# A change to a kernel

A Trainium2 kernel in Tile. Each change is traced through the code before it is run; then its result is given, and at the end why.

## The inputs

From the reference program:

~~~python
D_MODEL = 1024
BATCH = 1
SEQ = 512
DEPTH = 2
N_EVEN = (DEPTH + 1) // 2
N_ODD = DEPTH // 2
MIX_W = D_MODEL
A_WIDTH = MIX_W // 2
A_GROUPS = 8
A_GDIM = A_WIDTH // A_GROUPS
CHUNK = 128
B_WIDTH = MIX_W // 2
B_HEADS = 8
B_HDIM = B_WIDTH // B_HEADS
QBLOCK = 128
C_HEADS = 4
C_V = MIX_W // C_HEADS
C_QK = C_V // 2
C_CHUNK = 128
CONV_W = 4
D_FF = 4 * D_MODEL
EV_IN = 2 * A_WIDTH + 3 * B_WIDTH
OD_IN = 2 * C_HEADS * C_QK + 2 * C_HEADS * C_V + 2 * C_HEADS
EPS = 1e-6
kernel_name = 'hybrid_gmlp_stickbreak_mlstm_trunk'
_drawn_inputs = setup_inputs
def setup_inputs(seed: int = 0) -> dict:
    key = jax.random.key(seed)
    ks = jax.random.split(key, 24)
    nrm = lambda k, shape, s: jax.random.normal(k, shape, jnp.float32) * s
    gain = lambda k, shape: 1.0 + 0.05 * jax.random.normal(k, shape, jnp.float32)
    f_base = jnp.linspace(3.0, 6.0, C_HEADS, dtype=jnp.float32)
    return {
        'x': nrm(ks[0], (BATCH, SEQ, D_MODEL), 1.0),
        'mix_norm_g': gain(ks[1], (DEPTH, D_MODEL)),
        'mlp_norm_g': gain(ks[2], (DEPTH, D_MODEL)),
        'mlp_w1': nrm(ks[3], (DEPTH, D_MODEL, D_FF), D_MODEL ** -0.5),
        'mlp_w2': nrm(ks[4], (DEPTH, D_FF, D_MODEL), D_FF ** -0.5),
        'ev_w_in': nrm(ks[5], (N_EVEN, D_MODEL, EV_IN), D_MODEL ** -0.5),
        'ev_w_out': nrm(ks[6], (N_EVEN, MIX_W, D_MODEL), MIX_W ** -0.5),
        'sg_ln_g': gain(ks[7], (N_EVEN, A_WIDTH)),
        'sg_ln_b': nrm(ks[8], (N_EVEN, A_WIDTH), 0.02),
        'sg_w': nrm(ks[9], (N_EVEN, A_GROUPS, CHUNK, CHUNK), CHUNK ** -0.5),
        'sg_b': 1.0 + nrm(ks[10], (N_EVEN, A_GROUPS, CHUNK), 0.1),
        'sb_q_norm_g': gain(ks[11], (N_EVEN, B_HDIM)),
        'sb_k_norm_g': gain(ks[12], (N_EVEN, B_HDIM)),
        'od_w_in': nrm(ks[13], (N_ODD, D_MODEL, OD_IN), D_MODEL ** -0.5),
        'od_conv_w': nrm(ks[14], (N_ODD, CONV_W, 2 * C_HEADS * C_QK), CONV_W ** -0.5),
        'od_conv_b': nrm(ks[15], (N_ODD, 2 * C_HEADS * C_QK), 0.02),
        'od_i_b': nrm(ks[16], (N_ODD, C_HEADS), 0.1),
        'od_f_b': f_base[None, :] + nrm(ks[17], (N_ODD, C_HEADS), 0.1),
        'od_out_norm_g': gain(ks[18], (N_ODD, MIX_W)),
        'od_w_out': nrm(ks[19], (N_ODD, MIX_W, D_MODEL), MIX_W ** -0.5),
    }
def setup_inputs(seed=0):
    import zlib
    import numpy as np
    out = dict(_drawn_inputs(seed))
    spreads = {}
    factors = {'sg_ln_g': 3.794,
     'sg_ln_b': 8.0,
     'sb_q_norm_g': 5.829,
     'sb_k_norm_g': 6.418,
     'od_conv_b': 8.0,
     'od_i_b': 64.0,
     'od_out_norm_g': 3.77}
    for name, (base, spread) in spreads.items():
        noise = np.random.default_rng([zlib.crc32(name.encode()), seed]).standard_normal(out[name].shape)
        drawn = base * np.exp(spread * noise) if base else spread * noise
        out[name] = jnp.asarray(drawn.astype(out[name].dtype))
    for name, factor in factors.items():
        out[name] = (out[name] * factor).astype(out[name].dtype)
    return out
~~~

## The kernel

This version passes the check below.

~~~python
import itertools
from contextlib import ExitStack
import numpy as np
import concourse.bacc as bacc
import concourse.bass as bass
import concourse.tile as tile
from concourse import mybir
from concourse.bass_utils import run_bass_kernel_spmd
from concourse.masks import make_identity
F32 = mybir.dt.float32
F32R = mybir.dt.float32r
BF16 = mybir.dt.bfloat16
AF = mybir.ActivationFunctionType
ALU = mybir.AluOpType
AX = mybir.AxisListType
P = 128
T = 512
NT = 4
D = 1024
KT = 8
EPS = 1e-6
NEG = -1e30
PC = {}
_o = 0
for _n, _w in (("mixg0", 8), ("qng", 1), ("kng", 1),
               ("ong", 8), ("convw", 32), ("convb", 8), ("sgb", 8)):
    PC[_n] = (_o, _o + _w)
    _o += _w
PCOLS = _o
def _col(v):
    return np.ascontiguousarray(v.reshape(-1, P).T)
def prepare(i):
    f = lambda n: np.asarray(i[n])
    x = f("x")[0]
    hu = []
    def act_cols(w, c0, width):
        per = 1024 // width
        t = w[:, c0:c0 + width].reshape(KT // per, per, P, width)
        for a in range(KT // per):
            hu.append(t[a].transpose(1, 0, 2).reshape(P, 1024))
    def stat_cols(w, c0):
        hu.append(w[:, c0:c0 + P].reshape(KT, P, P).transpose(1, 0, 2).reshape(P, 1024))
    def rows(w):
        for a in range(w.shape[0] // P):
            hu.append(w[a * P:(a + 1) * P])
    def mlp(l):
        w1, w2 = f("mlp_w1")[l], f("mlp_w2")[l]
        for g in range(8):
            for ft in range(4):
                stat_cols(w1, (4 * g + ft) * P)
            rows(w2[g * 512:(g + 1) * 512])
    ew, ow = f("ev_w_in")[0], f("od_w_in")[0]
    for c0 in (512, 0, 1536, 1024, 2048):
        act_cols(ew, c0, 512)
    rows(f("ev_w_out")[0])
    mlp(0)
    for h in range(4):
        if h != 1:
            act_cols(ow, 1024 + 256 * max(h, 1), 256)
        act_cols(ow, 2048 + 256 * h, 256)
        stat_cols(ow, 128 * h)
        stat_cols(ow, 512 + 128 * h)
    rows(f("od_w_out")[0])
    mlp(1)
    par = np.zeros((P, PCOLS), np.float32)
    def put(n, a):
        par[:a.shape[0], PC[n][0]:PC[n][1]] = a
    put("mixg0", _col(f("mix_norm_g")[0]))
    put("qng", np.tile(f("sb_q_norm_g")[0], 2)[:, None])
    put("kng", np.tile(f("sb_k_norm_g")[0], 2)[:, None])
    put("ong", _col(f("od_out_norm_g")[0]))
    put("convw", f("od_conv_w")[0].reshape(4, 8, P).transpose(2, 1, 0).reshape(P, 32))
    put("convb", _col(f("od_conv_b")[0]))
    put("sgb", f("sg_b")[0].T)
    v0 = np.concatenate([ow[:, 1024:1280], ow[:, 3072:3080]], 1)
    v0 = v0.reshape(2, 4, P, 264).transpose(0, 2, 1, 3).reshape(2, P, 1056)
    gains = [f("mlp_norm_g")[0], f("mix_norm_g")[1], f("mlp_norm_g")[1]]
    grow = np.stack([np.broadcast_to(g, (P, D)) for g in gains])
    gbias = np.broadcast_to(np.concatenate([f("od_i_b")[0], f("od_f_b")[0]]), (P, 8))
    sgw = f("sg_w")[0].transpose(2, 0, 1).reshape(P, 8 * P)
    lngb = np.stack([np.broadcast_to(f("sg_ln_g")[0], (P, 512)), np.broadcast_to(f("sg_ln_b")[0], (P, 512))], 1)
    s = np.arange(P)
    cm = np.zeros((P, 3 * P), np.float32)
    cm[:, 0:P] = np.where(s[None, :] < s[:, None], 0.0, NEG)
    cm[:, P:2 * P] = np.where(s[None, :] >= s[:, None], 0.0, NEG)
    cm[:, 2 * P:3 * P] = (s[None, :] >= s[:, None])
    return {
        "x": np.ascontiguousarray(x.reshape(NT, P, D)),
        "xT": np.ascontiguousarray(x.T.reshape(KT, P, NT, P).transpose(2, 1, 0, 3)),
        "wall": np.stack(hu),
        "par": par, "wv0": np.ascontiguousarray(v0), "grow": np.ascontiguousarray(grow), "gbias": np.ascontiguousarray(gbias), "sgw": np.ascontiguousarray(sgw), "lngb": np.ascontiguousarray(lngb), "cm": cm,
    }
def program(tc, I, O, dbg=None):
    nc = tc.nc
    with ExitStack() as ctx:
        _program(ctx, tc, nc, I, O, dbg or {})
def _program(ctx, tc, nc, I, O, dbg):
    pool = lambda n, b=1: ctx.enter_context(tc.tile_pool(name=n, bufs=b))
    act, dve, pe, gp = nc.scalar, nc.vector, nc.tensor, nc.gpsimd
    f = lambda t: t.bitcast(F32)
    const = pool("const")
    wpool = pool("w")
    xpool = pool("x")
    st = pool("st", 2)
    ps = ctx.enter_context(tc.tile_pool(name="ps", bufs=1, space=bass.MemoryType.PSUM))
    NB = {"A": 2, "B": 3, "C": 2, "O": 1}
    cnt = [0]
    def bank(tag, dt=F32):
        cnt[0] += 1
        return ps.tile([P, 512], dt, name=f"ps{tag}{cnt[0]}", tag=f"ps{tag}", bufs=NB[tag])
    def sm(w, name, bufs=4):
        cnt[0] += 1
        return st.tile([P, w], F32, name=f"{name}{cnt[0]}", tag=name, bufs=bufs)
    wall = I["wall"]
    n_hu = wall.shape[0] + 2
    V0 = 20 + 8 + 64
    wq = []
    LA = 6
    def w_fetch():
        i = len(wq)
        if i < 4:
            raw = ld.tile([P, 1024], F32, name=f"wr{i}", tag="wr0", bufs=4)
        else:
            raw = wpool.tile([P, 1056], F32, name=f"wr{i}", tag="wr", bufs=2)
        hi = wpool.tile([P, 1056], F32R, name=f"wh{i}", tag="wh", bufs=6)
        lo = wpool.tile([P, 1056], F32R, name=f"wl{i}", tag="wl", bufs=6)
        n = 1056 if 0 <= i - V0 < 2 else 1024
        src = I["wv0"][i - V0] if n == 1056 else wall[i if i < V0 else i - 2]
        nc.sync.dma_start(out=raw[:, :n], in_=src)
        act.activation(hi[:, :n], raw[:, :n], AF.Copy)
        dve.tensor_tensor(lo[:, :n], raw[:, :n], f(hi[:, :n]), op=ALU.subtract)
        wq.append((hi, lo))
    wpos = [0]
    def w_take(n):
        a = wpos[0]
        wpos[0] += n
        while len(wq) < min(n_hu, wpos[0] + LA):
            w_fetch()
        return wq[a:a + n]
    par = const.tile([P, PCOLS], F32, name="par")
    nc.sync.dma_start(out=par, in_=I["par"])
    pc = lambda n, k=0, w=1: par[:, PC[n][0] + k:PC[n][0] + k + w]
    xhi = xpool.tile([P, KT, T], F32R, name="xhi")
    xlo = xpool.tile([P, KT, T], F32R, name="xlo")
    xs = [xpool.tile([P, D], F32, name=f"xres{t}") for t in range(NT)]
    r1 = [None] * NT
    r2 = [None] * NT
    er2 = [None] * NT
    def tts(t):
        return slice(t * P, (t + 1) * P)
    def stats(t, want):
        a = sm(2, "ssq")
        for hf in range(2):
            j = junk.tile([P, 512], F32, name=f"jk{cnt[0]}_{hf}", tag="jk", bufs=1)
            act.activation(j, xs[t][:, hf * 512:(hf + 1) * 512], AF.Square, accum_out=a[:, hf:hf + 1])
        ms = sm(1, "ms")
        dve.tensor_tensor(ms, a[:, 0:1], a[:, 1:2], op=ALU.add)
        me = sm(1, "me")
        dve.tensor_scalar(me, ms, 1.0 / D, EPS, op0=ALU.mult, op1=ALU.add)
        if want == "r2":
            r = sm(1, "r2")
            dve.reciprocal(r, me)
            r2[t] = r
        else:
            r = sm(1, "r1")
            gp.tensor_tensor(r, me, nhalf[:, 0:1], op=ALU.pow)
            r1[t] = r
            if want == "r1e":
                e = sm(1, "er2")
                dve.tensor_scalar(e, me, EPS, None, op0=ALU.mult)
                er2[t] = e
    def split_scaled(dhi, dlo, src, g):
        act.activation(dhi, src, AF.Copy, scale=g)
        dve.scalar_tensor_tensor(dlo, src, g, f(dhi), op0=ALU.mult, op1=ALU.subtract)
    def split(dhi, dlo, src):
        act.activation(dhi, src, AF.Copy)
        dve.tensor_tensor(dlo, src, f(dhi), op=ALU.subtract)
    def x_transpose(t, tr, gb):
        for q in range(2):
            c = slice(q * 512, (q + 1) * 512)
            xg = tr.tile([P, 512], F32, name=f"xg{cnt[0]}", tag="xg", bufs=2)
            gp.tensor_tensor(xg, xs[t][:, c], gb[:, c], op=ALU.mult)
            b = bank("B")
            for k in range(4):
                pe.transpose(b[:, k * P:(k + 1) * P], xg[:, k * P:(k + 1) * P], ident)
            split(xhi[:, 4 * q:4 * q + 4, tts(t)], xlo[:, 4 * q:4 * q + 4, tts(t)], b.rearrange("p (k t) -> p k t", k=4))
    def mm3(out, lh, ll, rh, rl, first, last):
        pe.matmul(out, lhsT=lh, rhs=rh, start=first, stop=False)
        pe.matmul(out, lhsT=lh, rhs=rl, start=False, stop=False)
        pe.matmul(out, lhsT=ll, rhs=rh, start=False, stop=last)
    junk = pool("junk")
    nhalf = const.tile([P, 8], F32, name="nhalf")
    dve.memset(nhalf, -0.5)
    warm = sm(8, "warm")
    act.activation(warm, nhalf, AF.Gelu_apprx_tanh)
    g3 = pc("mixg0", 0, KT).unsqueeze(2).to_broadcast([P, KT, P])
    with tc.tile_pool(name="ld", bufs=1) as ld:
        xr = [ld.tile([P, KT, P], F32, name=f"xTr{t}") for t in range(NT)]
        def x_load(t, k0, k1, eng):
            v = xr[t][:, k0:k1]
            nc.sync.dma_start(out=v, in_=I["xT"][t][:, k0:k1])
            eng.tensor_tensor(v, v, g3[:, k0:k1], op=ALU.mult)
            split(xhi[:, k0:k1, tts(t)], xlo[:, k0:k1, tts(t)], v)
        x_load(0, 0, 2, dve)
        w_fetch()
        x_load(0, 2, KT, dve)
        w_fetch()
        w_fetch()
        w_fetch()
        for t in range(1, NT):
            x_load(t, 0, KT, gp)
        for t in range(NT):
            nc.sync.dma_start(out=xs[t], in_=I["x"][t])
            stats(t, "r1e")
    ident = const.tile([P, P], F32, name="ident")
    make_identity(nc, ident)
    identb = const.tile([P, P], BF16, name="identb")
    dve.tensor_copy(identb, ident)
    maskb = const.tile([P, P], BF16, name="maskb")
    tags = itertools.cycle("AAO")
    def act_chunk(hus, per, width, evac, tags=tags):
        for t in range(NT):
            b = bank(next(tags))
            for kt in range(KT):
                hi, lo = hus[kt // per]
                o = (kt % per) * width
                mm3(b[:, :width], xhi[:, kt, tts(t)], xlo[:, kt, tts(t)], hi[:, o:o + width], lo[:, o:o + width],
                    kt == 0, kt == KT - 1)
            evac(t, b[:, :width])
    def w_out(nk, hus, yh, yl):
        for t in range(NT):
            for hf in range(2):
                b = bank("A")
                for k in range(nk):
                    hi, lo = hus[k]
                    mm3(b, yh(k, t), yl(k, t), hi[:, hf * 512:(hf + 1) * 512], lo[:, hf * 512:(hf + 1) * 512],
                        k == 0, k == nk - 1)
                xv = xs[t][:, hf * 512:(hf + 1) * 512]
                dve.tensor_tensor(xv, b, xv, op=ALU.add)
            yield t
    def enter(gen, norm, want):
        with tc.tile_pool(name=f"tr{norm}", bufs=1) as tr:
            gb = tr.tile([P, D], F32, name=f"gb{norm}")
            nc.sync.dma_start(out=gb, in_=I["grow"][norm])
            def after(t):
                x_transpose(t, tr, gb)
                if want == "r1":
                    stats(t, want)
            for t in gen:
                if t:
                    after(t - 1)
            after(NT - 1)
        if want == "r2":
            for t in range(NT):
                stats(t, want)
    ev = ExitStack()
    epool = lambda n, b=1: ev.enter_context(tc.tile_pool(name=n, bufs=b))
    yap = epool("ya")
    yah = yap.tile([P, 4, T], F32R, name="yah")
    yal = yap.tile([P, 4, T], F32R, name="yal")
    with ExitStack() as gx:
        gpool = gx.enter_context(tc.tile_pool(name="gm", bufs=1))
        cm = gpool.tile([P, 3 * P], F32, name="cm")
        nc.sync.dma_start(out=cm, in_=I["cm"])
        dve.tensor_copy(maskb, cm[:, :P])
        lngb = gpool.tile([P, 2, 512], F32, name="lngb")
        nc.sync.dma_start(out=lngb, in_=I["lngb"])
        sgr = gpool.tile([P, 8 * P], F32, name="sgr")
        nc.sync.dma_start(out=sgr, in_=I["sgw"])
        sgh = gpool.tile([P, 8, P], F32R, name="sgh")
        sgl = gpool.tile([P, 8, P], F32R, name="sgl")
        s3 = sgr.rearrange("p (g t) -> p g t", g=8)
        dve.tensor_tensor(s3, s3, cm[:, 2 * P:].unsqueeze(1).to_broadcast([P, 8, P]), op=ALU.mult)
        split(sgh.rearrange("p g t -> p (g t)"), sgl.rearrange("p g t -> p (g t)"), sgr)
        vgh = gpool.tile([P, NT, 512], F32R, name="vgh")
        vgl = gpool.tile([P, NT, 512], F32R, name="vgl")
        mixed = gpool.tile([P, NT, 512], F32, name="mixed")
        def vg_evac(t, b):
            g = gpool.tile([P, 512], F32, name=f"vge{t}", tag="ge", bufs=3)
            act.activation(g, b, AF.Gelu_apprx_tanh, scale=r1[t])
            bs = sm(6, "bs")
            dve.bn_stats(bs, g)
            mv = sm(2, "mv")
            dve.bn_aggr(mv, bs)
            ve = sm(1, "ve")
            dve.tensor_scalar(ve, mv[:, 1:2], EPS, None, op0=ALU.add)
            rs = sm(1, "rs")
            gp.tensor_tensor(rs, ve, nhalf[:, 0:1], op=ALU.pow)
            dve.tensor_scalar(g, g, mv[:, 0:1], rs, op0=ALU.subtract, op1=ALU.mult)
            dve.tensor_tensor(g, g, lngb[:, 0, :], op=ALU.mult)
            dve.tensor_tensor(g, g, lngb[:, 1, :], op=ALU.add)
            split(vgh[:, t, :], vgl[:, t, :], g)
        act_chunk(w_take(4), 2, 512, vg_evac)
        def mixing():
            for gq in range(4):
                b = bank("B")
                for gi in range(2):
                    g = 2 * gq + gi
                    cs = slice(g * 64, (g + 1) * 64)
                    mm3(b[:, gi * 256:(gi + 1) * 256], sgh[:, g, :], sgl[:, g, :], vgh[:, :, cs], vgl[:, :, cs], True, True)
                for gi in range(2):
                    g = 2 * gq + gi
                    act.activation(mixed[:, :, g * 64:(g + 1) * 64],
                                   b[:, gi * 256:(gi + 1) * 256].rearrange("p (b c) -> p b c", b=NT),
                                   AF.Identity, bias=pc("sgb", g))
        def u_evac(t, b):
            g = gpool.tile([P, 512], F32, name=f"ue{t}", tag="ge", bufs=3)
            act.activation(g, b, AF.Gelu_apprx_tanh, scale=r1[t])
            if t == 0:
                mixing()
            dve.tensor_tensor(g, g, mixed[:, t, :], op=ALU.mult)
            c = bank("C")
            for k in range(4):
                pe.transpose(c[:, k * P:(k + 1) * P], g[:, k * P:(k + 1) * P], ident)
            split(yah[:, :, tts(t)], yal[:, :, tts(t)], c.rearrange("p (k t) -> p k t", k=4))
        act_chunk(w_take(4), 2, 512, u_evac)
    with ExitStack() as ax:
        ap = ax.enter_context(tc.tile_pool(name="at", bufs=1))
        qn = [ap.tile([P, 512], F32, name=f"qn{t}") for t in range(NT)]
        kn = [ap.tile([P, 1024], F32, name=f"kn{t}") for t in range(NT)]
        vc = ap.tile([P, NT, 8, 2, 64], F32R, name="vc")
        kng8 = ap.tile([P, 1], F32, name="kng8")
        dve.tensor_scalar(kng8, pc("kng"), 0.125, None, op0=ALU.mult)
        AO = (0, 512, 896, 1152)
        fl = lambda a: a[:, 0:3, :].rearrange("p k t -> p (k t)")
        ath = [fl(xhi), ap.tile([P, 1408], F32R, name="ath1")]
        atl = [fl(xlo), ap.tile([P, 1408], F32R, name="atl1")]
        def qk_evac(dst, dup):
            def ev_(t, b):
                j = junk.tile([P, 512], F32, name=f"sq{cnt[0]}", tag="jk", bufs=1)
                act.activation(j, b, AF.Square)
                ss = sm(8, "ss8")
                dve.tensor_reduce(ss, j.rearrange("p (h d) -> p h d", h=8), axis=AX.X, op=ALU.add)
                dve.tensor_scalar(ss, ss, 1.0 / 64, er2[t], op0=ALU.mult, op1=ALU.add)
                rs = sm(8, "rs8")
                gp.tensor_tensor(rs, ss, nhalf, op=ALU.pow)
                b3 = b.rearrange("p (h d) -> p h d", h=8)
                r3 = rs.unsqueeze(2).to_broadcast([P, 8, 64])
                if dup:
                    d4 = dst[t].rearrange("p (h e d) -> p h e d", h=8, e=2)
                    for e in range(2):
                        dve.tensor_tensor(d4[:, :, e, :], b3, r3, op=ALU.mult)
                else:
                    dve.tensor_tensor(dst[t].rearrange("p (h d) -> p h d", h=8), b3, r3, op=ALU.mult)
            return ev_
        act_chunk(w_take(4), 2, 512, qk_evac(kn, True))
        act_chunk(w_take(4), 2, 512, qk_evac(qn, False))
        def v_evac(t, b):
            split_scaled(vc[:, t, :, 0, :], vc[:, t, :, 1, :], b.rearrange("p (h d) -> p h d", h=8), r1[t])
        def tok_transpose(src, c0):
            c = bank("B")
            for t in range(NT):
                pe.transpose(c[:, tts(t)], src[t][:, c0:c0 + P], ident)
            return c
        qst = {}
        def head_scores(h):
            if h % 2 == 0:
                c = tok_transpose(qn, h * 64)
                for e in range(2):
                    es = slice(64 * e, 64 * e + 64)
                    qs = ap.tile([P, 512], F32R, name=f"qs{h + e}", tag="qs", bufs=3)
                    act.activation(qs[:64], c[es], AF.Copy, scale=pc("qng")[es])
                    dve.scalar_tensor_tensor(qs[64:], c[es], pc("qng")[es], f(qs[:64]), op0=ALU.mult, op1=ALU.subtract)
                    qst[h + e] = qs
            qs = qst[h]
            c = tok_transpose(kn, h * P)
            kh = ap.tile([P, 512], F32R, name=f"kh{h}", tag="kh", bufs=2)
            kl = ap.tile([P, 512], F32R, name=f"kl{h}", tag="kl", bufs=2)
            split_scaled(kh, kl, c, kng8)
            aa = [None] * NT
            z01 = None
            for tb in (3, 2, 1, 0):
                if tb > 1:
                    z = bank("B")
                else:
                    z01 = z01 if z01 is not None else bank("B")
                    z = z01[:, tb * 256:(tb + 1) * 256]
                n = P * (tb + 1)
                w = max(n, 256)
                pe.matmul(z[:, :w], lhsT=qs[:, tts(tb)], rhs=kh[:, :w], start=True, stop=False)
                pe.matmul(z[:, n - P:n], lhsT=identb, rhs=maskb[:, :P], start=False, stop=False)
                pe.matmul(z[:, :w], lhsT=qs[:, tts(tb)], rhs=kl[:, :w], start=False, stop=True)
                m = ap.tile([P, n], F32, name=f"m{h}_{tb}", tag=f"m{tb}", bufs=1)
                a = ap.tile([P, n], F32, name=f"a{h}_{tb}", tag=f"a{tb}", bufs=2)
                act.activation(m, z[:, :n], AF.Sigmoid, scale=-1.0)
                act.activation(a, z[:, :n], AF.Sigmoid)
                dve.tensor_tensor_scan(m[:, ::-1], m[:, ::-1], ones.to_broadcast([P, n]), 1.0,
                                       op0=ALU.mult, op1=ALU.mult)
                eng = dve if tb == 3 else gp
                eng.tensor_tensor(a[:, :n - 1], a[:, :n - 1], m[:, 1:n], op=ALU.mult)
                aa[tb] = a
            return aa
        ones = ap.tile([P, 1], F32, name="ones")
        gp.memset(ones, 1.0)
        def head_out(h, aa):
            hi, lo = ath[h % 2], atl[h % 2]
            for js in ((0,), (1,), (2, 3)):
                c = bank("C")
                n = 0
                for j in js:
                    for tb in range(j, NT):
                        pe.transpose(c[:, n:n + P], aa[tb][:, j * P:(j + 1) * P], ident)
                        n += P
                if len(js) == 1:
                    split(hi[:, AO[j]:AO[j] + n], lo[:, AO[j]:AO[j] + n], c[:, :n])
                else:
                    split(hi[:, 896:1152], lo[:, 896:1152], c[:, :256])
                    split(hi[:, 1280:1408], lo[:, 1280:1408], c[:, 256:384])
            o = bank("O")
            for j in range(NT):
                t0 = min(j, 2) * P
                v2 = vc[:, j, h].rearrange("p e d -> p (e d)")
                for i, w in enumerate((hi, lo)):
                    pe.matmul(o[:, t0:], lhsT=v2, rhs=w[:, AO[j]:AO[j] + T - t0], start=j == 0 and i == 0,
                              stop=j == NT - 1 and i == 1)
            pr = slice((h % 2) * 64, (h % 2) * 64 + 64)
            yh, yl = xhi[pr, 4 + h // 2, :], xlo[pr, 4 + h // 2, :]
            ot = junk.tile([P, T], F32, name=f"ot{h}", tag="jk", bufs=1)[pr]
            act.activation(ot, o[64:], AF.Copy)
            dve.tensor_tensor(ot, o[:64], ot, op=ALU.add)
            act.activation(yh, ot, AF.Copy)
            gp.tensor_tensor(yl, ot, f(yh), op=ALU.subtract)
        pend = [head_scores(0), head_scores(1)]
        act_chunk(w_take(4), 2, 512, v_evac, itertools.cycle("A"))
        for a in ath + atl:
            gp.memset(f(a[:, 1152:1280]), 0.0)
        for h in range(8):
            if 2 <= h + 1 < 8:
                pend.append(head_scores(h + 1))
            head_out(h, pend.pop(0))
        for _ in w_out(4, w_take(4), lambda k, t: yah[:, k, tts(t)], lambda k, t: yal[:, k, tts(t)]):
            pass
    ev.close()
    enter(w_out(4, w_take(4), lambda k, t: xhi[:, 4 + k, tts(t)], lambda k, t: xlo[:, 4 + k, tts(t)]), 0, "r2")
    def mlp(last, nxt):
        with tc.tile_pool(name="mlp", bufs=1) as mp:
            for g in range(8):
                hs = []
                for ft in range(4):
                    (wh, wl), = w_take(1)
                    b = bank("AC"[ft % 2])
                    parts = ((0, 512),) if g or ft > 1 else ((0, 256), (256, 512))
                    for a0, a1 in parts:
                        for kt in range(KT):
                            cs = slice(kt * P, (kt + 1) * P)
                            mm3(b[:, a0:a1], wh[:, cs], wl[:, cs], xhi[:, kt, a0:a1], xlo[:, kt, a0:a1], kt == 0, kt == KT - 1)
                    r = mp.tile([P, T], F32, name=f"r{cnt[0]}", tag="r", bufs=2)
                    act.activation(r, b, AF.Relu)
                    s = mp.tile([P, T], F32, name=f"s{cnt[0]}", tag="s", bufs=2)
                    dve.scalar_tensor_tensor(s, b, 0.0, r, op0=ALU.max, op1=ALU.mult)
                    hh = mp.tile([P, T], F32R, name=f"hh{cnt[0]}", tag="hh", bufs=8)
                    hl = mp.tile([P, T], F32R, name=f"hl{cnt[0]}", tag="hl", bufs=8)
                    split(hh, hl, s)
                    hs.append((hh, hl))
                ws = w_take(4)
                def group(g=g, hs=hs, ws=ws):
                  for t in range(NT):
                    for hf in range(2):
                        b = bank("B")
                        c2 = slice(hf * 512, (hf + 1) * 512)
                        for ft in range(4):
                            mm3(b, hs[ft][0][:, tts(t)], hs[ft][1][:, tts(t)], ws[ft][0][:, c2], ws[ft][1][:, c2],
                                ft == 0, ft == 3)
                        xv = xs[t][:, c2]
                        nq = 2 if last and g == 7 and t == NT - 1 else 1
                        for e in range(nq):
                            cq = slice(e * 512 // nq, (e + 1) * 512 // nq)
                            dve.scalar_tensor_tensor(xv[:, cq], b[:, cq], r2[t], xv[:, cq], op0=ALU.mult, op1=ALU.add)
                            if last and g == 7:
                                nc.sync.dma_start(out=O["out"][t][:, hf * 512 + cq.start:hf * 512 + cq.stop], in_=xv[:, cq])
                    yield t
                if g == 7 and nxt:
                    enter(group(), *nxt)
                else:
                    for _ in group():
                        pass
    if dbg.get("stop") == "even":
        for t in range(NT):
            nc.sync.dma_start(out=O["out"][t], in_=xs[t])
        return
    vx = ExitStack()
    vpool = vx.enter_context(tc.tile_pool(name="vp", bufs=1))
    gpre = vpool.tile([P, NT, 8], F32, name="gpre")
    gbias = vpool.tile([P, 8], F32, name="gbias")
    nc.sync.dma_start(out=gbias, in_=I["gbias"])
    vch = {}
    def v_tiles(h):
        vhs = [vpool.tile([P, 258], F32R, name=f"vh{h}_{t}", tag=f"vh{t}", bufs=2) for t in range(NT)]
        vls = [vpool.tile([P, 258], F32R, name=f"vl{h}_{t}", tag=f"vl{t}", bufs=2) for t in range(NT)]
        for t in range(NT):
            gp.memset(f(vhs[t][:, 256:257]), 1.0)
            gp.memset(f(vhs[t][:, 257:258]), 0.0)
            gp.memset(f(vls[t][:, 256:258]), 0.0)
        vch[h] = (vhs, vls)
    v_tiles(0)
    mlp(False, (1, "r1"))
    if dbg.get("stop") == "mlp0":
        for t in range(NT):
            nc.sync.dma_start(out=O["out"][t], in_=xs[t])
        return
    with ExitStack() as ox:
        op_ = ox.enter_context(tc.tile_pool(name="od", bufs=1))
        dslot = lambda n, dt: op_.tile([P, 1280], dt, name=n, tag="dd", bufs=7)
        dd = [dslot(f"dd{h}", F32) for h in range(4)]
        yo = {}
        DO = (0, 512, 896, 1152)
        gcol = [op_.tile([P, 68], F32, name=f"gcol{t}") for t in range(NT)]
        emax = [op_.tile([P, 4], F32, name=f"emax{t}") for t in range(NT)]
        R1b = op_.tile([P, T], F32, name="R1b")
        onesq = op_.tile([P, 1], F32, name="onesq")
        gp.memset(onesq, 1.0)
        o3 = ox.enter_context(ExitStack())
        late = []
        def lp():
            if not late:
                late.append(o3.enter_context(tc.tile_pool(name="od3", bufs=1)))
            return late[0]
        def chunk256(hus, evac, width=256):
            act_chunk(hus, 4, width, evac)
        sog = {}
        def proj_v(h):
            if h:
                v_tiles(h)
            vhs, vls = vch[h]
            def evac(t, b):
                if h == 0:
                    dve.scalar_tensor_tensor(gpre[:, t, :], b[:, 256:], r1[t], gbias, op0=ALU.mult, op1=ALU.add)
                split_scaled(vhs[t][:, :256], vls[t][:, :256], b[:, :256], r1[t])
            chunk256(w_take(2), evac, 256 if h else 264)
        def proj_og(h):
            so = [op_.tile([P, 256], F32, name=f"so{h}_{t}", tag=f"so{t}", bufs=2) for t in range(NT)]
            sog[h] = so
            chunk256(w_take(2), lambda t, b: act.activation(so[t], b, AF.Sigmoid, scale=r1[t]))
        def gates():
            with tc.tile_pool(name="gate", bufs=1) as g_:
                maskt = g_.tile([P, P], F32, name="maskt")
                nc.sync.dma_start(out=maskt, in_=I["cm"][:, P:2 * P])
                rb = bank("B")
                for t in range(NT):
                    pe.transpose(rb[:, tts(t)], r1[t].to_broadcast([P, P]), ident)
                act.activation(R1b, rb, AF.Copy)
                pi, pf = bank("B"), bank("B")
                for t in range(NT):
                    pe.transpose(pi[:4, tts(t)], gpre[:, t, 0:4], ident)
                    pe.transpose(pf[:4, tts(t)], gpre[:, t, 4:8], ident)
                row = lambda n: g_.tile([4, T], F32, name=n)
                lf, t1, B, G = row("lf"), row("t1"), row("Bc"), g_.tile([68, T], F32, name="G")
                gp.memset(G, 0.0)
                act.activation(t1, pf[:4], AF.Abs)
                act.activation(t1, t1, AF.Exp, scale=-1.0)
                act.activation(t1, t1, AF.Ln, bias=1.0)
                dve.scalar_tensor_tensor(lf, pf[:4], 0.0, t1, op0=ALU.min, op1=ALU.subtract)
                dve.tensor_tensor_scan(B, onesr, lf, 0.0, op0=ALU.mult, op1=ALU.add)
                dve.tensor_tensor(G[0:4], pi[:4], B, op=ALU.subtract)
                dve.tensor_tensor_scan(t1, onesr, G[0:4], 0.0, op0=ALU.mult, op1=ALU.max)
                dve.scalar_tensor_tensor(G[32:36], B, -1.0, t1, op0=ALU.mult, op1=ALU.subtract)
                dve.tensor_scalar(G[64:68], t1, -1.0, None, op0=ALU.mult)
                for t in range(NT):
                    c = bank("C")
                    pe.transpose(c[:, :68], G[:, tts(t)], ident[:68, :68])
                    dve.tensor_copy(gcol[t], c[:, :68])
                    act.activation(emax[t], c[:, 32:36], AF.Exp)
                for h in range(4):
                    nb = bank("B")
                    for t in range(NT):
                        pe.transpose(nb[:, tts(t)], gcol[t][:, 64 + h:65 + h].to_broadcast([P, P]), ident)
                    for j in range(3):
                        act.activation(dd[h][:, DO[j] + P:DO[j] + T - j * P], nb[:, (j + 1) * P:], AF.Exp, bias=gcol[j][:, h:h + 1])
                    nd = g_.tile([P, NT, P], F32, name=f"nd{h}", tag="nd", bufs=2)
                    dve.tensor_tensor(nd, nb.rearrange("p (j t) -> p j t", j=NT),
                                      maskt.unsqueeze(1).to_broadcast([P, NT, P]), op=ALU.add)
                    for j in range(NT):
                        act.activation(dd[h][:, DO[j]:DO[j] + P], nd[:, j, :], AF.Exp, bias=gcol[j][:, h:h + 1])
        onesr = onesq[0:4, 0:1].to_broadcast([4, T])
        def proj_qk(h, which):
            (wh, wl), = w_take(1)
            ct = which * 4 + h
            b = bank(next(tags))
            for kt in range(KT):
                cs = slice(kt * P, (kt + 1) * P)
                mm3(b, wh[:, cs], wl[:, cs], xhi[:, kt, :], xlo[:, kt, :], kt == 0, kt == KT - 1)
            qc = lp().tile([P, T + 4], F32, name=f"qc{ct}", tag="qc", bufs=2)
            gp.memset(qc[:, 0:4], 0.0)
            dve.tensor_tensor(qc[:, 4:], b, R1b, op=ALU.mult)
            y = lp().tile([P, T], F32, name=f"cy{ct}", tag="cy", bufs=3)
            cw = lambda i: par[:, PC["convw"][0] + ct * 4 + i:PC["convw"][0] + ct * 4 + i + 1]
            dve.tensor_scalar(y, qc[:, 4:], cw(3), pc("convb", ct), op0=ALU.mult, op1=ALU.add)
            for i in range(3):
                dve.scalar_tensor_tensor(y, qc[:, 1 + i:1 + i + T], cw(i), y, op0=ALU.mult, op1=ALU.add)
            sg = qc[:, 4:]
            act.activation(sg, y, AF.Sigmoid)
            if which:
                dve.scalar_tensor_tensor(y, y, float(128 ** -0.5), sg, op0=ALU.mult, op1=ALU.mult)
            else:
                dve.tensor_tensor(y, y, sg, op=ALU.mult)
            hi = lp().tile([P, T], F32R, name=f"qkh{ct}", tag=f"qkh{which}", bufs=1)
            lo = lp().tile([P, T], F32R, name=f"qkl{ct}", tag=f"qkl{which}", bufs=1)
            split(hi, lo, y)
            return hi, lo
        SO = (0, 512, 896, 1152)
        def mlstm(h, q, k):
            sh = lp().tile([P, 1408], F32R, name=f"sh{h}", tag="sh", bufs=1)
            sl = lp().tile([P, 1408], F32R, name=f"sl{h}", tag="sl", bufs=1)
            for j in range(NT):
                t0 = min(j, 2) * P
                n = T - j * P
                z = bank("B")
                mm3(z[:, t0:], k[0][:, tts(j)], k[1][:, tts(j)], q[0][:, t0:], q[1][:, t0:], True, True)
                s = lp().tile([P, T], F32, name=f"sx{h}_{j}", tag="cy", bufs=3)
                dve.tensor_tensor(s[:, :n], z[:, j * P:], dd[h][:, DO[j]:DO[j] + n], op=ALU.mult)
                split(sh[:, SO[j]:SO[j] + n], sl[:, SO[j]:SO[j] + n], s[:, :n])
            vhs, vls = vch[h]
            if h < 3:
                yo[h] = [dslot(f"yo{h}{n}", F32R)[:, :2 * T].rearrange("p (e t) -> p e t", e=2) for n in "hl"]
            else:
                yo[h] = [xhi[:, 6:8], xlo[:, 6:8]]
            for t in range(NT):
                nm = bank("B")
                for j in range(t + 1):
                    cs = slice(SO[j] + (t - j) * P, SO[j] + (t - j + 1) * P)
                    mm3(nm[:, :258], sh[:, cs], sl[:, cs], vhs[j], vls[j], j == 0, j == t)
                jk = junk.tile([P, 512], F32, name=f"jq{h}_{t}", tag="jk", bufs=1)
                sq = sm(1, "nsq")
                act.activation(jk[:, :256], nm[:, :256], AF.Square, accum_out=sq)
                dn = sm(1, "dn")
                act.activation(dn, nm[:, 256:257], AF.Abs)
                dve.tensor_scalar(dn, dn, emax[t][:, h:h + 1], None, op0=ALU.max)
                d2 = sm(1, "d2")
                dve.scalar_tensor_tensor(d2, dn, EPS, dn, op0=ALU.mult, op1=ALU.mult)
                dve.scalar_tensor_tensor(d2, sq, 1.0 / 256, d2, op0=ALU.mult, op1=ALU.add)
                rs = sm(1, "nrs")
                gp.tensor_tensor(rs, d2, nhalf[:, 0:1], op=ALU.pow)
                y = lp().tile([P, 256], F32, name=f"yn{h}_{t}", tag="yn", bufs=2)
                dve.scalar_tensor_tensor(y, nm[:, :256], rs, sog[h][t], op0=ALU.mult, op1=ALU.mult)
                c = bank("C")
                for e in range(2):
                    pe.transpose(c[:, e * P:(e + 1) * P], y[:, e * P:(e + 1) * P], ident)
                for e in range(2):
                    kt = 2 * h + e
                    split_scaled(yo[h][0][:, e, tts(t)], yo[h][1][:, e, tts(t)], c[:, e * P:(e + 1) * P], pc("ong", kt))
        for h in range(4):
            if h == 0:
                proj_v(0)
                gates()
                proj_v(1)
            elif h > 1:
                proj_v(h)
            proj_og(h)
            q = proj_qk(h, 0)
            k = proj_qk(h, 1)
            mlstm(h, q, k)
        yv = lambda n, k0: lambda k, t: yo[(k0 + k) // 2][n][:, (k0 + k) % 2, tts(t)]
        for _ in w_out(4, w_take(4), yv(0, 0), yv(1, 0)):
            pass
        o3.close()
        enter(w_out(4, w_take(4), yv(0, 4), yv(1, 4)), 2, "r2")
    vx.close()
    if dbg.get("stop") == "odd":
        for t in range(NT):
            nc.sync.dma_start(out=O["out"][t], in_=xs[t])
        return
    mlp(True, None)
def kernel(**inputs):
    arrays = prepare(inputs)
    nc = bacc.Bacc("TRN2", target_bir_lowering=False, num_devices=1)
    ins = {n: nc.dram_tensor(n, a.shape, mybir.dt.from_np(a.dtype), kind="ExternalInput").ap() for n, a in arrays.items()}
    out = nc.dram_tensor("out", (NT, P, D), F32, kind="ExternalOutput").ap()
    with tile.TileContext(nc, schedule_with_timeline_sim=True) as tc:
        program(tc, ins, {"out": out})
    r = run_bass_kernel_spmd(nc, [arrays], core_ids=[0])
    return r.results[0]["out"].reshape(1, T, D)
~~~

## The check

Each version is built for the chip and then run in the instruction-level simulator with its race detector on. The run must end, and the outputs must be finite and agree with the reference within bounds. A version can fail by a data race, a semaphore race, a deadlock, NaN or inf, wrong values, a read of memory that it has not written, or a refusal by the build. The simulator fills memory that was never written with NaN and refuses most reads of bytes that still belong to an earlier tile. Tile gives a tile its slot at its first write; tiles of one tag take their slots in the order in which the code first writes them, while other ready work may be reordered; a deadlock over slots is found when the kernel is built.

## Change 1, to the kernel above

~~~diff
--- before.py
+++ after.py
@@ -116,6 +116,8 @@
     V0 = 20 + 8 + 64
     wq = []
     LA = 6
+    LAV = 4
+    RATE = 0.2
     def w_fetch():
         i = len(wq)
         if i < 4:
@@ -128,13 +130,13 @@
         src = I["wv0"][i - V0] if n == 1056 else wall[i if i < V0 else i - 2]
         nc.sync.dma_start(out=raw[:, :n], in_=src)
         act.activation(hi[:, :n], raw[:, :n], AF.Copy)
-        dve.tensor_tensor(lo[:, :n], raw[:, :n], f(hi[:, :n]), op=ALU.subtract)
+        (gp if i in range(14,30) else dve).tensor_tensor(lo[:, :n], raw[:, :n], f(hi[:, :n]), op=ALU.subtract)
         wq.append((hi, lo))
     wpos = [0]
-    def w_take(n):
+    def w_take(n, la=LA):
         a = wpos[0]
         wpos[0] += n
-        while len(wq) < min(n_hu, wpos[0] + LA):
+        while len(wq) < min(n_hu, wpos[0] + la):
             w_fetch()
         return wq[a:a + n]
     par = const.tile([P, PCOLS], F32, name="par")
@@ -350,9 +352,18 @@
         def tok_transpose(src, c0):
             c = bank("B")
             for t in range(NT):
-                pe.transpose(c[:, tts(t)], src[t][:, c0:c0 + P], ident)
+                i = pe.transpose(c[:, tts(t)], src[t][:, c0:c0 + P], ident)
+            step(i)
             return c
         qst = {}
+        fill = []
+        acc = [0.0]
+        def step(ins):
+            acc[0] += RATE if fill else 0
+            if acc[0] >= 1:
+                acc[0] -= 1
+                with tc.issue_after(ins.ins):
+                    next(fill[0], None)
         def head_scores(h):
             if h % 2 == 0:
                 c = tok_transpose(qn, h * 64)
@@ -379,7 +390,7 @@
                 w = max(n, 256)
                 pe.matmul(z[:, :w], lhsT=qs[:, tts(tb)], rhs=kh[:, :w], start=True, stop=False)
                 pe.matmul(z[:, n - P:n], lhsT=identb, rhs=maskb[:, :P], start=False, stop=False)
-                pe.matmul(z[:, :w], lhsT=qs[:, tts(tb)], rhs=kl[:, :w], start=False, stop=True)
+                step(pe.matmul(z[:, :w], lhsT=qs[:, tts(tb)], rhs=kl[:, :w], start=False, stop=True))
                 m = ap.tile([P, n], F32, name=f"m{h}_{tb}", tag=f"m{tb}", bufs=1)
                 a = ap.tile([P, n], F32, name=f"a{h}_{tb}", tag=f"a{tb}", bufs=2)
                 act.activation(m, z[:, :n], AF.Sigmoid, scale=-1.0)
@@ -399,8 +410,9 @@
                 n = 0
                 for j in js:
                     for tb in range(j, NT):
-                        pe.transpose(c[:, n:n + P], aa[tb][:, j * P:(j + 1) * P], ident)
+                        i = pe.transpose(c[:, n:n + P], aa[tb][:, j * P:(j + 1) * P], ident)
                         n += P
+                step(i)
                 if len(js) == 1:
                     split(hi[:, AO[j]:AO[j] + n], lo[:, AO[j]:AO[j] + n], c[:, :n])
                 else:
@@ -411,8 +423,9 @@
                 t0 = min(j, 2) * P
                 v2 = vc[:, j, h].rearrange("p e d -> p (e d)")
                 for i, w in enumerate((hi, lo)):
-                    pe.matmul(o[:, t0:], lhsT=v2, rhs=w[:, AO[j]:AO[j] + T - t0], start=j == 0 and i == 0,
-                              stop=j == NT - 1 and i == 1)
+                    x_ = pe.matmul(o[:, t0:], lhsT=v2, rhs=w[:, AO[j]:AO[j] + T - t0], start=j == 0 and i == 0,
+                                   stop=j == NT - 1 and i == 1)
+                step(x_)
             pr = slice((h % 2) * 64, (h % 2) * 64 + 64)
             yh, yl = xhi[pr, 4 + h // 2, :], xlo[pr, 4 + h // 2, :]
             ot = junk.tile([P, T], F32, name=f"ot{h}", tag="jk", bufs=1)[pr]
@@ -420,15 +433,28 @@
             dve.tensor_tensor(ot, o[:64], ot, op=ALU.add)
             act.activation(yh, ot, AF.Copy)
             gp.tensor_tensor(yl, ot, f(yh), op=ALU.subtract)
+        def w_out_pieces(hus):
+            for t in range(NT):
+                for hf in range(2):
+                    c2 = slice(hf * 512, (hf + 1) * 512)
+                    for k in range(4):
+                        if k == 0:
+                            b = bank("A")
+                        mm3(b, yah[:, k, tts(t)], yal[:, k, tts(t)], hus[k][0][:, c2], hus[k][1][:, c2], k == 0, k == 3)
+                        if k == 3:
+                            xv = xs[t][:, c2]
+                            dve.tensor_tensor(xv, b, xv, op=ALU.add)
+                        yield
         pend = [head_scores(0), head_scores(1)]
-        act_chunk(w_take(4), 2, 512, v_evac, itertools.cycle("A"))
-        for a in ath + atl:
-            gp.memset(f(a[:, 1152:1280]), 0.0)
+        act_chunk(w_take(4, LAV), 2, 512, v_evac, itertools.cycle("A"))
+        pieces = w_out_pieces(w_take(4, 0))
+        fill[:] = [pieces]
         for h in range(8):
             if 2 <= h + 1 < 8:
                 pend.append(head_scores(h + 1))
             head_out(h, pend.pop(0))
-        for _ in w_out(4, w_take(4), lambda k, t: yah[:, k, tts(t)], lambda k, t: yal[:, k, tts(t)]):
+        fill.clear()
+        for _ in pieces:
             pass
     ev.close()
     enter(w_out(4, w_take(4), lambda k, t: xhi[:, 4 + k, tts(t)], lambda k, t: xlo[:, 4 + k, tts(t)]), 0, "r2")
~~~

### Trace

1. The hunks in order.
 - `LAV = 4` and `RATE = 0.2` are new constants.
 - `w_fetch`: the `lo` subtraction moves from `dve` to `gp` for i in 14..29 (tags wr, wh, wl).
 - `w_take` gains the argument `la`.
 - `tok_transpose` keeps its last transpose and calls `step(i)`. `fill`, `acc` and `step` are new.
 - `head_scores` and `head_out` call `step` on PE instructions.
 - `w_out_pieces` is a generator over psA banks, `yah`/`yal`, and `xs`.
 - The v chunk uses look-ahead 4, and the output weights are taken with look-ahead 0 before the head loop.
 - The two lines `for a in ath + atl:` / `gp.memset(f(a[:, 1152:1280]), 0.0)` are gone.
 - The old `w_out` loop becomes a drain of `pieces`.

2. Is the gpsimd subtraction legal? Its operands are `raw`, `f(hi)` and `lo`, all SBUF tiles with one shape, [128, 1024]. The Trainium skill on PSUM bars GpSimd from PSUM only, and no PSUM operand occurs here. `hi` is written by `act.activation(hi[:, :n], ...)` before it, a dependency Tile tracks. The operation closes as legal.

3. Weight counts. The five `act_cols` calls give 4 half units each, so 20 in all.
 - The k chunk takes 8..11 and fetches to 18. The q chunk takes 12..15 and fetches to 22.
 - The v chunk takes 16..19 with look-ahead 4 and fetches to 24.
 - `w_take(4, 0)` returns 20..23 and needs len(wq) of 24, already reached, so it fetches nothing.
 - The later `w_take(4)` inside `enter` sets wpos to 28 and fetches 24..33.

 Could the wh/wl slots lock? With 6 buffers, tiles 20..23 stay held through the head loop. Tiles 18 and 19 are free after the v chunk, so 24 and 25 can land there. Tile 26 waits for 20, whose readers are the pieces. Those pieces wait for `yah`, psA banks and `xs`, none of which needs tile 26 or later. No cycle appears.

4. Does `step` reorder anything wrongly? Before the head loop `fill` is empty, so `acc` stays at 0.0. With `fill` set, every fifth step (up to float rounding) issues one piece under `tc.issue_after(ins.ins)`, which adds edges from later PE instructions to an earlier PE instruction. Such edges point backwards in program order and cannot form a cycle among themselves.
 - Steps per `head_out`: 3 for the `js` tuples and 4 for j, making 7. Over 8 heads that is 56.
 - `head_scores(2..7)` gives 5 or 6 each, 33 in total.
 - The total is 89, so about 17 of 32 pieces run inside the loop and the drain runs the rest.

 The first piece allocates `b = bank("A")` at k == 0, and the same generator frame keeps `b` until k == 3. Its `mm3` flags are start at k == 0 and stop at k == 3.

5. Do interleaved matmuls disturb the open psA group? The Trainium skill's PSUM page says that a `first_mm` clears bits over its own 2 KiB bank and written quadrants only. The scores use psB, transposes psC, the head output psO, each its own bank. The psA group is left alone. `itertools.cycle("A")` in the v chunk also uses psA, but its tiles are finished through `v_evac` before a slot is reused. In `head_out`, `enumerate` rebinds `i`, but `step(i)` follows the transposes and `step(x_)` the matmuls, so each receives an instruction. Closed.

6. Who reads columns 1152:1280 of `ath`/`atl` now? `AO = (0, 512, 896, 1152)`. Trips of `head_out`:
 - js (0,): n reaches 512, writes 0:512.
 - js (1,): n reaches 384, writes 512:896.
 - js (2, 3): j=2 fills c 0:256 and j=3 fills c 256:384. The writes are `hi[:, 896:1152]` and `hi[:, 1280:1408]`.

 Columns 1152:1280 receive no write in any trip.

 Reads: `rhs=w[:, AO[j]:AO[j] + T - t0]` with `t0 = min(j, 2) * P`.
 - j=0 reads 0:512. j=1 has t0=128 and reads 512:896. j=2 has t0=256 and reads 896:1152.
 - j=3 has t0=256 and reads 1152:1152+512-256, which is 1152:1408.

 The first 128 columns of that read are the gap, standing for key block 3 against query block 2, which must be zero.

7. Does another line put zeros there? For h even, `ath[0]` is `fl(xhi)`, the flattened k 0..2 of `xhi`. Column 1152 is k=2, tokens 128..255. Those bytes hold the scaled x, finite and non-zero. The j=3 matmul therefore adds v times x into `o[:, 256:384]`, a wrong sum for block 2.

 For h odd, `ath1` and `atl1` are fresh tiles of 1408 columns in pool `at`. The only writers after the change are the splits of step 6. The removed memsets were the only writers of 1152:1280. Neither `step` nor `w_out_pieces` touches `ath`.

8. What does the odd read meet? At h=1, j=3, i=0 the PE reads `ath1[:, 1152:1408]`, including 128 columns that this tile never wrote. Pool `at` opens after `gm` closes, so the bytes either were an earlier tile's (refused as such) or are untouched NaN. The read occurs on every schedule. NaN would come out only downstream of the same read, and the wrong finite values of head 0 show only at the final comparison, which the run would not reach.

9. Weighing. The gpsimd move, the look-ahead, the piece interleaving and the banks all close. The removed zero fill leaves a certain read of unwritten bytes in `ath1`/`atl1` at head 1, and a silent error at head 0. The forecast is that the run stops at the read of memory this tile never wrote, with NaN the next likeliest report.

Verdict before the run: it reads memory that it has not written, or goes out of bounds (chance of passing: 2 in 100).

### Result

The version read memory that it had not written, or went out of bounds.

~~~text
RuntimeError: Attempt to read data for sbuf tensor ath1_635 (id: 136) accessed memory that's potentially conflicting with
  - ue1_540 (line 309, 
~~~

## Trying a fix

Steps 6 to 8 found this: `ath1_635` is the odd-head operand whose gap 1152:1280 lost its zeros, and `ue1_540`, from line 309, is likely the earlier pool `gm` tile under it. The message is cut after that line. The four zero fills must return after the v chunk.

~~~diff
--- before.py
+++ after.py
@@ -448,4 +448,6 @@
         pend = [head_scores(0), head_scores(1)]
         act_chunk(w_take(4, LAV), 2, 512, v_evac, itertools.cycle("A"))
+        for a in ath + atl:
+            gp.memset(f(a[:, 1152:1280]), 0.0)
         pieces = w_out_pieces(w_take(4, 0))
         fill[:] = [pieces]
~~~

The fills cover 1152:1280 of all four operands once, and no split in `head_out` overwrites that range. Placed after the v chunk, they do not destroy `xhi` and `xlo` before its matmuls read them. They add no tile and no space. The remaining risk is a second fault hidden behind the first, in the `issue_after` edges or in the psA bank held across pieces; the traced slots and banks show no cycle, so passing is likely. Chance of passing: 93 in 100.

The patched version passed the check.

The pass confirms that the missing zeros stopped the run and that no second failure lay behind them; the patched version was not run on a chip. The patch cures the fault and keeps the whole change apart from its deletion of the fills. "The four zero fills must return after the v chunk" holds for the two on `xhi` and `xlo`; the code lets those on `ath1` and `atl1` stand earlier. That `gm` lay beneath was marked as likely.

## Why change 1 failed

The check decides the case: a matmul's read of bytes that still belong to an earlier tile is refused, and neither a new tile nor the close of a pool writes any bytes. Before the change the deleted loop filled the gap in all four operands once, and since no split overwrites it, that served all eight heads.

By the code a chip would be harmed too (not run): the even heads would multiply `vc` by the scaled x in `xhi` and `xlo`, and odd heads by leftover bytes, corrupting `o[:, 256:384]`.

The trace in hindsight. The forecast before the run was right. Step 6 decided it, by listing the written ranges against the slice read; step 7 showed that nothing else zeroes the gap, and step 8 named the refused tile. The counts of steps 3 and 4 hold when recounted: half units 20 to 23 for the output weights, 56 plus 33 steps making 89, about 17 of 32 pieces in the loop. The message settles step 8's alternative: the bytes were an earlier tile's. The patched version passed with the gpsimd subtraction, the look-ahead and the pieces unchanged, which supports steps 2 to 5 in the simulator. Step 5 gives the transposes to psC alone, but those of `tok_transpose` go to psB; neither uses psA, so its conclusion stands. Step 7's silent error touches heads 0, 2, 4 and 6, not head 0 alone as steps 8 and 9 put it. psO has one buffer, so head 0's sum was already wrong when head 1 read `ath1`; the run stopped before the final comparison that would have shown it, and the same fills remove it.

To carry over. When an edit around a loop removes a memset, compare the ranges the loop writes with every slice a matmul reads, for every buffer of the rotation: a padded operand may have had its zeros from that memset alone.
